# A change to a kernel

A Trainium2 kernel in Tile for eight cores. Each change is traced through the code before it is run; then its result is given, and at the end why.

## The reference

~~~python
import jax, jax.numpy as jnp
from jax import lax
import numpy as np
D_MODEL = 1024
BATCH = 1
SEQ = 1024
DEPTH = 1
HEAD_DIM = 64
H_GROUP = D_MODEL // 128
W_GROUP = H_GROUP * HEAD_DIM
N_GROUPS = 3
D_MIX = N_GROUPS * W_GROUP
D_IN = N_GROUPS * 4 * W_GROUP + H_GROUP
CHUNK = 64
N_LEFT_CHUNKS = 8
BAND = (N_LEFT_CHUNKS + 1) * CHUNK
REL_CLIP = 128
Q_BLOCK = 128
EPS = 1e-6
kernel_name = "hymba_style_sb_chunk_fox_hybrid"
def rmsnorm(x, g):
    xf = x.astype(jnp.float32)
    y = xf * lax.rsqrt(jnp.mean(xf * xf, axis=-1, keepdims=True) + EPS) * g.astype(jnp.float32)
    return y.astype(x.dtype)
def split_heads(t):
    b, s, _ = t.shape
    return t.reshape(b, s, H_GROUP, HEAD_DIM).transpose(0, 2, 1, 3)
def merge_heads(t):
    b, h, s, d = t.shape
    return t.transpose(0, 2, 1, 3).reshape(b, s, h * d)
def stick_breaking_attention(q, k, v):
    b, h, s, d = q.shape
    nb = s // Q_BLOCK
    scale = d ** -0.5
    qb = q.reshape(b, h, nb, Q_BLOCK, d).transpose(2, 0, 1, 3, 4)
    s_pos = jnp.arange(s)
    def block(args):
        qi, i = args
        t_pos = i * Q_BLOCK + jnp.arange(Q_BLOCK)
        z = jnp.einsum('bhqd,bhkd->bhqk', qi, k).astype(jnp.float32) * scale
        causal = s_pos[None, :] < t_pos[:, None]
        log_1m = jnp.where(causal, jax.nn.log_sigmoid(-z), 0.0)
        after = lax.cumsum(log_1m, axis=3, reverse=True) - log_1m
        w = jnp.where(causal, jnp.exp(jax.nn.log_sigmoid(z) + after), 0.0)
        return jnp.einsum('bhqk,bhkd->bhqd', w.astype(v.dtype), v)
    o = lax.map(block, (qb, jnp.arange(nb)))
    return o.transpose(1, 2, 0, 3, 4).reshape(b, h, s, d)
def chunked_relpos_attention(q, k, v, rel_bias):
    b, h, s, d = q.shape
    nc = s // CHUNK
    pad = N_LEFT_CHUNKS * CHUNK
    scale = d ** -0.5
    kp = jnp.pad(k, ((0, 0), (0, 0), (pad, 0), (0, 0)))
    vp = jnp.pad(v, ((0, 0), (0, 0), (pad, 0), (0, 0)))
    qc = q.reshape(b, h, nc, CHUNK, d).transpose(2, 0, 1, 3, 4)
    i_pos = jnp.arange(CHUNK)
    j_pos = jnp.arange(BAND)
    rel = i_pos[:, None] - j_pos[None, :] + pad
    bias = rel_bias[:, jnp.clip(rel, -REL_CLIP, REL_CLIP) + REL_CLIP].astype(jnp.float32)
    def block(args):
        qi, n = args
        kb = lax.dynamic_slice_in_dim(kp, n * CHUNK, BAND, axis=2)
        vb = lax.dynamic_slice_in_dim(vp, n * CHUNK, BAND, axis=2)
        z = jnp.einsum('bhqd,bhkd->bhqk', qi, kb).astype(jnp.float32) * scale + bias
        valid = (n * CHUNK - pad + j_pos) >= 0
        p = jax.nn.softmax(jnp.where(valid, z, -jnp.inf), axis=-1)
        return jnp.einsum('bhqk,bhkd->bhqd', p.astype(vb.dtype), vb)
    o = lax.map(block, (qc, jnp.arange(nc)))
    return o.transpose(1, 2, 0, 3, 4).reshape(b, h, s, d)
def forgetting_attention(q, k, v, log_f):
    b, h, s, d = q.shape
    nb = s // Q_BLOCK
    scale = d ** -0.5
    cum = lax.cumsum(log_f, axis=2)
    qb = q.reshape(b, h, nb, Q_BLOCK, d).transpose(2, 0, 1, 3, 4)
    cb = cum.reshape(b, h, nb, Q_BLOCK).transpose(2, 0, 1, 3)
    s_pos = jnp.arange(s)
    def block(args):
        qi, ci, i = args
        t_pos = i * Q_BLOCK + jnp.arange(Q_BLOCK)
        z = (jnp.einsum('bhqd,bhkd->bhqk', qi, k).astype(jnp.float32) * scale
             + ci[..., :, None] - cum[..., None, :])
        causal = s_pos[None, :] <= t_pos[:, None]
        p = jax.nn.softmax(jnp.where(causal, z, -jnp.inf), axis=-1)
        return jnp.einsum('bhqk,bhkd->bhqd', p.astype(v.dtype), v)
    o = lax.map(block, (qb, cb, jnp.arange(nb)))
    return o.transpose(1, 2, 0, 3, 4).reshape(b, h, s, d)
def hybrid_layer(x, norm_g, w_in, b_forget, q_norm_ch, k_norm_ch, q_norm_fox, k_norm_fox, rel_bias, w_out):
    h = rmsnorm(x, norm_g)
    proj = jnp.einsum('bsd,dp->bsp', h, w_in)
    split_points = [W_GROUP * (i + 1) for i in range(N_GROUPS * 4)]
    (q_sb, k_sb, v_sb, g_sb,
     q_ch, k_ch, v_ch, g_ch,
     q_fx, k_fx, v_fx, g_fx,
     f_logit) = jnp.split(proj, split_points, axis=-1)
    o_sb = stick_breaking_attention(split_heads(q_sb), split_heads(k_sb), split_heads(v_sb))
    o_ch = chunked_relpos_attention(rmsnorm(split_heads(q_ch), q_norm_ch),
                                    rmsnorm(split_heads(k_ch), k_norm_ch),
                                    split_heads(v_ch), rel_bias)
    log_f = jax.nn.log_sigmoid(f_logit.astype(jnp.float32) + b_forget.astype(jnp.float32))
    o_fx = forgetting_attention(rmsnorm(split_heads(q_fx), q_norm_fox),
                                rmsnorm(split_heads(k_fx), k_norm_fox),
                                split_heads(v_fx), log_f.transpose(0, 2, 1))
    mixed = jnp.concatenate([merge_heads(o_sb) * jax.nn.silu(g_sb),
                             merge_heads(o_ch) * jax.nn.silu(g_ch),
                             merge_heads(o_fx) * jax.nn.silu(g_fx)], axis=-1)
    return x + jnp.einsum('bsm,md->bsd', mixed, w_out)
def setup_float32(seed: int = 0) -> dict:
    key = jax.random.key(0)
    ks = jax.random.split(key, 10)
    f32 = jnp.float32
    x = jax.random.normal(ks[0], (BATCH, SEQ, D_MODEL), f32)
    norm_g = 1.0 + 0.02 * jax.random.normal(ks[1], (DEPTH, D_MODEL), f32)
    w_in = jax.random.normal(ks[2], (DEPTH, D_MODEL, D_IN), f32) * D_MODEL ** -0.5
    b_forget = 3.0 + 0.5 * jax.random.normal(ks[3], (DEPTH, H_GROUP), f32)
    q_norm_ch = 1.0 + 0.02 * jax.random.normal(ks[4], (DEPTH, HEAD_DIM), f32)
    k_norm_ch = 1.0 + 0.02 * jax.random.normal(ks[5], (DEPTH, HEAD_DIM), f32)
    q_norm_fox = 1.0 + 0.02 * jax.random.normal(ks[6], (DEPTH, HEAD_DIM), f32)
    k_norm_fox = 1.0 + 0.02 * jax.random.normal(ks[7], (DEPTH, HEAD_DIM), f32)
    rel_bias = 0.5 * jax.random.normal(ks[8], (DEPTH, H_GROUP, 2 * REL_CLIP + 1), f32)
    w_out = jax.random.normal(ks[9], (DEPTH, D_MIX, D_MODEL), f32) * D_MIX ** -0.5
    return {"x": x, "norm_g": norm_g, "w_in": w_in, "b_forget": b_forget,
            "q_norm_ch": q_norm_ch, "k_norm_ch": k_norm_ch,
            "q_norm_fox": q_norm_fox, "k_norm_fox": k_norm_fox,
            "rel_bias": rel_bias, "w_out": w_out}
def reference_float32(x, norm_g, w_in, b_forget, q_norm_ch, k_norm_ch, q_norm_fox, k_norm_fox, rel_bias, w_out):
    for l in range(DEPTH):
        x = hybrid_layer(x, norm_g[l], w_in[l], b_forget[l], q_norm_ch[l], k_norm_ch[l],
                         q_norm_fox[l], k_norm_fox[l], rel_bias[l], w_out[l])
    return x
_drawn_inputs = setup_float32
def setup_float32(seed=0):
    import zlib
    import numpy as np
    out = dict(_drawn_inputs(seed))
    spreads = {}
    factors = {'norm_g': 6.671,
     'q_norm_ch': 8.0,
     'k_norm_ch': 8.0,
     'q_norm_fox': 8.0,
     'k_norm_fox': 8.0,
     'rel_bias': 3.834}
    for name, (base, spread) in spreads.items():
        noise = np.random.default_rng([zlib.crc32(name.encode()), seed]).standard_normal(out[name].shape)
        drawn = base * np.exp(spread * noise) if base else spread * noise
        out[name] = __import__('jax').numpy.asarray(drawn.astype(out[name].dtype))
    for name, factor in factors.items():
        out[name] = (out[name] * factor).astype(out[name].dtype)
    return out
def setup_inputs():
    return {k: jnp.asarray(v).astype(jnp.bfloat16) for k, v in setup_float32(0).items()}
def reference(**inputs):
    out = reference_float32(**{k: v.astype(jnp.float32) for k, v in inputs.items()})
    return jax.tree.map(lambda v: v.astype(jnp.bfloat16), out)
~~~

## The kernel

This version passes the check below.

~~~python
import concourse.bass as bass
import concourse.tile as tile
from concourse import mybir
from concourse import replica_groups as rgs
BF = mybir.dt.bfloat16
FH = mybir.dt.float16
F32 = mybir.dt.float32
ALU = mybir.AluOpType
ACT = mybir.ActivationFunctionType
AX = mybir.AxisListType
NEG = -1.0e30
def input_shard_spec():
    return {}
def kernel(tc, ins, outs):
    nc = tc.nc
    x, w_in, w_out = ins["x"], ins["w_in"], ins["w_out"]
    out = outs[0]
    pid = nc.partition_id()
    S, D, NB = 1024, 1024, 8
    import contextlib
    with contextlib.ExitStack() as ctx:
        ctx.enter_context(nc.allow_non_contiguous_dma(reason="small strided parameter loads"))
        const = ctx.enter_context(tc.tile_pool(name="const", bufs=1))
        work = ctx.enter_context(tc.tile_pool(name="work", bufs=2))
        ps = ctx.enter_context(tc.tile_pool(name="ps", bufs=6, space=bass.MemoryType.PSUM))
        dram = ctx.enter_context(tc.tile_pool(name="dram", bufs=1, space=bass.MemoryType.DRAM))
        ET = mybir.EngineType
        MAN = {ET.Activation, ET.DVE, ET.PE, ET.Pool}
        ctx.enter_context(tc.manual_schedule(engines=MAN))
        def pst():
            return ps.tile([128, 512], F32, name="ps")
        def ptt(dt):
            return ps.tile([128, 1024], dt, name="pt", tag="pt", bufs=2)
        xall = const.tile([128, NB, D], BF, name="xall")
        xn = [xall[:, b, :] for b in range(NB)]
        wq = const.tile([128, 8, 129], BF, name="wq")
        wn = const.tile([128, 8, 256], BF, name="wn")
        wv = const.tile([128, 8, 384], BF, name="wv")
        def load_x(b, eng):
            eng.dma_start(out=xn[b], in_=x[0, b * 128:(b + 1) * 128, :])
        def load_w(dst, sec, n):
            col = pid * n + sec * 512
            nc.sync.dma_start(out=dst, in_=w_in[0, :, bass.ds(col, n)].rearrange("(k p) c -> p k c", p=128))
        gcol_b = const.tile([128, 8], BF, name="gcol_b")
        rb = const.tile([1, 257], BF, name="rb")
        load_x(0, nc.scalar)
        nc.scalar.dma_start(out=gcol_b[:], in_=ins["norm_g"][0, :].rearrange("(k p) -> p k", p=128))
        load_x(1, nc.scalar)
        load_x(2, nc.scalar)
        load_w(wq[:, :, 0:64], 0, 64)
        load_w(wq[:, :, 64:128], 1, 64)
        load_w(wq[:, :, 128:129], 12, 1)
        bfg_b = const.tile([128, 1], BF, name="bfg_b")
        nc.sync.dma_start(out=bfg_b[:], in_=ins["b_forget"][0:1, bass.ds(pid, 1)].to_broadcast([128, 1]))
        for b in range(3, 8):
            load_x(b, nc.sync)
        nc.sync.dma_start(out=rb[:], in_=ins["rel_bias"][0, bass.ds(pid, 1), :])
        for j, sec in enumerate((4, 5, 8, 9)):
            load_w(wn[:, :, 64 * j:64 * j + 64], sec, 64)
        gn_b = const.tile([128, 3], BF, name="gn_b")
        colv = lambda a: ins[a][0, :].rearrange("(p o) -> p o", o=1)
        nc.sync.dma_start(out=gn_b[0:64, 0:1], in_=colv("q_norm_ch"))
        nc.sync.dma_start(out=gn_b[64:128, 0:1], in_=colv("k_norm_ch"))
        nc.sync.dma_start(out=gn_b[0:64, 1:2], in_=colv("q_norm_fox"))
        nc.sync.dma_start(out=gn_b[0:64, 2:3], in_=colv("k_norm_fox"))
        for g in range(3):
            load_w(wv[:, :, 64 * g:64 * g + 64], 4 * g + 2, 64)
        for g in range(3):
            load_w(wv[:, :, 192 + 64 * g:192 + 64 * g + 64], 4 * g + 3, 64)
        def tri(name, dt, val_on, val_off, op, base, cm, step):
            t = const.tile([128, 128], dt, name=name)
            nc.gpsimd.memset(t[:], val_on)
            nc.gpsimd.affine_select(out=t[:], in_=t[:], pattern=[[step, 128]], compare_op=op,
                                    fill=val_off, base=base, channel_multiplier=cm)
            return t
        idb = tri("idb", BF, 1.0, 0.0, ALU.is_equal, 0, 1, -1)
        mhalf = const.tile([128, 4], F32, name="mhalf")
        nc.gpsimd.memset(mhalf[:], -0.5)
        warm = const.tile([128, 512], BF, name="warm")
        nc.vector.memset(warm[:], 0.0)
        idh = const.tile([128, 128], FH, name="idh")
        nc.vector.tensor_copy(idh[:], idb[:])
        gcol = const.tile([128, 8], F32, name="gcol")
        for _ in range(7):
            p = pst()
            nc.tensor.matmul(p[:], warm[:, 0:128], warm[:], start=True, stop=True)
        hT = const.tile([128, 8, S], BF, name="hT")
        ss = const.tile([128, 8], F32, name="ss")
        rr = const.tile([128, 8], F32, name="rr")
        rh = const.tile([128, 8], F32, name="rh")
        e64 = const.tile([128, 8], F32, name="e64")
        ms = const.tile([128, 8], F32, name="ms")
        def stats(b):
            sq = work.tile([128, D], BF, name="sqx")
            c = slice(b, b + 1)
            nc.scalar.activation(sq[:], xn[b], ACT.Square, accum_out=ss[:, c])
        def stats1(b):
            c = slice(b, b + 1)
            nc.gpsimd.tensor_scalar(ms[:, c], ss[:, c], 1.0 / D, 1e-6, op0=ALU.mult, op1=ALU.add)
            nc.gpsimd.tensor_tensor(rr[:, c], ms[:, c], mhalf[:, 0:1], op=ALU.pow)
        def stats2():
            nc.gpsimd.tensor_scalar(e64[:], ms[:], 64e-6, None, op0=ALU.mult)
            nc.gpsimd.tensor_scalar(rh[:], rr[:], 0.5, None, op0=ALU.mult)
        def xT(b):
            p = ptt(BF)
            for k in range(8):
                nc.tensor.transpose(p[:, k * 128:(k + 1) * 128], xn[b][:, k * 128:(k + 1) * 128], idb[:])
            nc.vector.tensor_copy(hT[:, :, b * 128:(b + 1) * 128], p[:].rearrange("p (k t) -> p k t", k=8))
        wqs = const.tile([128, 8, 129], FH, name="wqs")
        wns = const.tile([128, 8, 256], FH, name="wns")
        wvs = const.tile([128, 8, 384], FH, name="wvs")
        def scale_w(dst, src, ks=range(8), eng=None):
            for k in ks:
                if eng is None:
                    nc.vector.tensor_scalar(dst[:, k, :], src[:, k, :], gcol[:, k:k + 1], None, op0=ALU.mult)
                else:
                    eng.activation(dst[:, k, :], src[:, k, :], ACT.Copy, scale=gcol[:, k:k + 1])
        qk = {n: const.tile([66, S], FH, name=n) for n in ("qS", "kS", "qC", "kC", "qF", "kF")}
        qS, kS, qC, kC, qF, kF = (qk[n] for n in ("qS", "kS", "qC", "kC", "qF", "kF"))
        nS = [const.tile([128, 128], FH, name=f"nS{b}") for b in range(2)]
        fb = const.tile([128, 8], F32, name="fb")
        fl = const.tile([128, 8], F32, name="fl")
        bfg = const.tile([128, 1], F32, name="bfg")
        vv = const.tile([128, 8, 3, 64], BF, name="vv")
        sg = const.tile([128, 8, 192], F32, name="sg")
        pS = {}
        def proj_sb(b):
            p = pst()
            for k in range(8):
                nc.tensor.matmul(p[:, 0:129], hT[:, k, b * 128:(b + 1) * 128], wqs[:, k, :],
                                 start=(k == 0), stop=(k == 7))
            n = work.tile([128, 128], FH, name="nS", bufs=4)
            nc.vector.tensor_scalar(n[:], p[:, 0:128], rr[:, b:b + 1], None, op0=ALU.mult)
            nc.scalar.activation(fb[:, b:b + 1], p[:, 128:129], ACT.Identity, scale=rr[:, b:b + 1], bias=bfg[:])
            pS[b] = n
        def sb_T(b):
            pt = pst()
            pv_ = pt[:].bitcast(FH) if hasattr(pt[:], "bitcast") else pt[:]
            for j in range(2):
                nc.tensor.transpose(pv_[:, j * 128:(j + 1) * 128], pS[b + j][:], idh[:])
            cs = slice(b * 128, (b + 2) * 128)
            nc.vector.tensor_scalar(qS[0:64, cs], pv_[0:64, 0:256], 0.125, None, op0=ALU.mult)
            nc.scalar.activation(kS[0:64, cs], pv_[64:128, 0:256], ACT.Copy)
        pre = const.tile([128, 8], F32, name="fpre")
        zero8 = const.tile([128, 8], F32, name="zero8")
        def fox_scan():
            nc.scalar.activation(fl[:], fb[:], ACT.Softplus, scale=-1.0)
            nc.vector.memset(pre[:, 0:1], 0.0)
            nc.vector.tensor_tensor_scan(pre[:, 1:8], fl[:, 0:7], zero8[:, 0:7], 0.0, op0=ALU.add, op1=ALU.add)
        def fox_cum():
            p = pst()
            nc.tensor.matmul(p[:, 0:8], ucum[:], fl[:], start=True, stop=False)
            nc.tensor.matmul(p[:, 0:8], onesf[:], pre[:], start=False, stop=True)
            nc.vector.tensor_copy(nn[:, :, 258], p[:, 0:8])
            nc.vector.tensor_tensor(nn[:, :, 259], p[:, 0:8], nn[:, :, 258], op=ALU.subtract)
        st = {}
        nn = const.tile([128, 8, 260], FH, name="nn")
        def proj_norm(b):
            p = pst()
            for k in range(8):
                nc.tensor.matmul(p[:, 0:256], hT[:, k, b * 128:(b + 1) * 128], wns[:, k, :],
                                 start=(k == 0), stop=(k == 7))
            sq = work.tile([128, 256], F32, name="sqh")
            nc.scalar.activation(sq[:], p[:, 0:256], ACT.Square)
            st["q", b] = (p, sq)
        def norm_red(b):
            p, sq = st["q", b]
            r = work.tile([128, 8], F32, name="rsh", bufs=4)
            nc.vector.tensor_reduce(r[:, 0:4], sq[:].rearrange("p (g c) -> p g c", g=4), axis=AX.X, op=ALU.add)
            nc.gpsimd.tensor_scalar(r[:, 4:8], r[:, 0:4], e64[:, b:b + 1], None, op0=ALU.add)
            nc.gpsimd.tensor_tensor(r[:, 4:8], r[:, 4:8], mhalf[:], op=ALU.pow)
            st["n", b] = (p, r)
        def norm_mul(b):
            p, r = st["n", b]
            n = nn[:, b, :]
            bc = lambda c: r[:, c:c + 2].unsqueeze(2).to_broadcast([128, 2, 64])
            nc.vector.tensor_tensor(n[:, 0:128].rearrange("p (g c) -> p g c", g=2),
                                    p[:, 0:128].rearrange("p (g c) -> p g c", g=2), bc(4), op=ALU.mult)
            nc.vector.tensor_tensor(n[:, 128:260].rearrange("p (g c) -> p g c", g=2)[:, :, 0:64],
                                    p[:, 128:256].rearrange("p (g c) -> p g c", g=2), bc(6), op=ALU.mult)
        pN = {}
        def norm_T(b):
            n = nn[:, b, :]
            j = b % 2
            if j == 0:
                pN[b // 2] = (ptt(FH), ptt(FH))
            pc, pf = pN[b // 2]
            nc.tensor.transpose(pc[:, j * 128:(j + 1) * 128], n[:, 0:128], idh[:])
            nc.tensor.transpose(pf[0:66, j * 128:(j + 1) * 128], n[:, 128:194], idh[:])
            nc.tensor.transpose(pf[0:66, 256 + j * 128:256 + (j + 1) * 128], n[:, 194:260], idh[:])
        def norm_ev(b):
            pc, pf = pN[b // 2]
            cs = slice((b - 1) * 128, (b + 1) * 128)
            nc.scalar.activation(qC[0:64, cs], pc[0:64, 0:256], ACT.Copy, scale=gn[0:64, 0:1])
            nc.scalar.activation(kC[0:64, cs], pc[64:128, 0:256], ACT.Copy, scale=gn[64:128, 0:1])
            nc.vector.tensor_scalar(qF[:, cs], pf[0:66, 0:256], gn[0:66, 1:2], None, op0=ALU.mult)
            nc.vector.tensor_scalar(kF[:, cs], pf[0:66, 256:512], gn[0:66, 2:3], None, op0=ALU.mult)
        def proj_v(b):
            p = pst()
            for k in range(8):
                nc.tensor.matmul(p[:, 0:384], hT[:, k, b * 128:(b + 1) * 128], wvs[:, k, :],
                                 start=(k == 0), stop=(k == 7))
            nc.vector.tensor_scalar(vv[:, b, :, :].rearrange("p g c -> p (g c)"), p[:, 0:192], rr[:, b:b + 1], None,
                                    op0=ALU.mult)
            gr = work.tile([128, 192], F32, name="gr", bufs=3)
            nc.scalar.activation(gr[:], p[:, 192:384], ACT.Copy, scale=rh[:, b:b + 1])
            st["g", b] = gr
        def gate(b):
            gr = st["g", b]
            th = work.tile([128, 192], F32, name="th")
            nc.scalar.activation(th[:], gr[:], ACT.Tanh)
            nc.vector.scalar_tensor_tensor(sg[:, b, :], th[:], 1.0, gr[:], op0=ALU.add, op1=ALU.mult)
        def c0_of(hf, kb):
            return max(0, kb * 128 - hf * 512)
        nkb = lambda hf: 4 * hf + 4
        lp, ap_ = {}, {}
        for hf in range(2):
            lp[hf] = const.tile([128, nkb(hf), 512], BF, name=f"lp{hf}")
            ap_[hf] = const.tile([128, nkb(hf), 512], BF, name=f"ap{hf}")
        wsb = ap_
        def sb_soft(hf, kb):
            c0 = c0_of(hf, kb)
            p = pst()
            q0 = hf * 512
            nc.tensor.matmul(p[:, c0:512], kS[:, kb * 128:(kb + 1) * 128], qS[:, q0 + c0:q0 + 512],
                             start=True, stop=True)
            nc.scalar.activation(lp[hf][:, kb, c0:512], p[:, c0:512], ACT.Softplus)
            nc.scalar.activation(ap_[hf][:, kb, c0:512], p[:, c0:512], ACT.Softplus, scale=-1.0)
            if kb >= 4 * hf:
                d = lp[hf][:, kb, c0:c0 + 128]
                nc.gpsimd.affine_select(out=d, in_=d, pattern=[[1, 128]], compare_op=ALU.is_gt,
                                        fill=0.0, base=0, channel_multiplier=-1)
        sufs = {hf: const.tile([128, nkb(hf), 512], BF, name=f"suf{hf}") for hf in range(2)}
        def sb_suf(hf, kb):
            if kb == 0:
                return
            ns = sufs[hf]
            c0 = c0_of(hf, kb)
            if kb == nkb(hf) - 1:
                nc.vector.tensor_copy(ns[:, kb, c0:512], lp[hf][:, kb, c0:512])
            else:
                cp = c0_of(hf, kb + 1)
                nc.vector.tensor_tensor(ns[:, kb, cp:512], ns[:, kb + 1, cp:512], lp[hf][:, kb, cp:512], op=ALU.add)
                if cp > c0:
                    nc.vector.tensor_copy(ns[:, kb, c0:cp], lp[hf][:, kb, c0:cp])
        def sb_w(hf, kb):
            last = kb == nkb(hf) - 1
            c0 = c0_of(hf, kb)
            p = pst()
            nc.tensor.matmul(p[:, c0:512], idb[:], ap_[hf][:, kb, c0:512], start=True, stop=False)
            nc.tensor.matmul(p[:, c0:512], ustr[:], lp[hf][:, kb, c0:512], start=False, stop=last)
            if not last:
                cp = c0_of(hf, kb + 1)
                nc.tensor.matmul(p[:, cp:512], onesb[:], sufs[hf][:, kb + 1, cp:512], start=False, stop=True)
            nc.scalar.activation(wsb[hf][:, kb, c0:512], p[:, c0:512], ACT.Exp, scale=-1.0)
            if kb >= 4 * hf:
                d = wsb[hf][:, kb, c0:c0 + 128]
                nc.gpsimd.affine_select(out=d, in_=d, pattern=[[1, 128]], compare_op=ALU.is_gt,
                                        fill=0.0, base=0, channel_multiplier=-1)
        def chunks_of(i, fox):
            if fox:
                return [list(range(c, min(c + 4, i + 1))) for c in range(0, i + 1, 4)]
            lo = max(0, i - 4)
            if i - lo == 4:
                return [[lo], list(range(lo + 1, i + 1))]
            return [list(range(lo, i + 1))]
        def att_z(i, fox):
            kt, qt = (kF, qF) if fox else (kC, qC)
            ch = chunks_of(i, fox)
            m = work.tile([128, 4], F32, name="mx", bufs=6)
            tiles = []
            for ci, bl in enumerate(ch):
                n = len(bl) * 128
                p = pst()
                adds = []
                for j, kb in enumerate(bl):
                    d = i - kb
                    cs = slice(j * 128, (j + 1) * 128)
                    if fox:
                        if d == 0:
                            adds.append((cs, idb[:], mc_qk[:]))
                    elif d == 1:
                        adds.append((slice(j * 128, (j + 2) * 128), idh[:], bb[:]))
                    elif d == 0 and j == 0:
                        adds.append((cs, idh[:], bb[:, 128:256]))
                    elif d == 4:
                        adds.append((cs, idb[:], mh4[:]))
                nc.tensor.matmul(p[:, 0:n], qt[:, i * 128:(i + 1) * 128], kt[:, bl[0] * 128:bl[0] * 128 + n],
                                 start=True, stop=not adds)
                for ai, (cs, l, r) in enumerate(adds):
                    nc.tensor.matmul(p[:, cs], l, r, start=False, stop=ai == len(adds) - 1)
                nc.vector.tensor_reduce(m[:, ci:ci + 1], p[:, 0:n], axis=AX.X, op=ALU.max, negate=True)
                tiles.append((p, n))
            if len(ch) == 2:
                nc.vector.tensor_tensor(m[:, 0:1], m[:, 0:1], m[:, 1:2], op=ALU.min)
            st[i, fox] = (m, tiles)
        den = const.tile([128, 8, 2], F32, name="den")
        def att_e(i, fox):
            m, tiles = st[i, fox]
            pr = work.tile([128, 1024], BF, name="pr", bufs=3)
            d = den[:, i, (1 if fox else 0):(2 if fox else 1)]
            o = 0
            for ci, (p, n) in enumerate(tiles):
                acc = d if ci == 0 else m[:, 2:3]
                nc.scalar.activation(pr[:, o:o + n], p[:, 0:n], ACT.Exp, bias=m[:, 0:1], accum_out=acc)
                o += n
            st["e", i, fox] = (pr, o, m, len(tiles))
        def att_t(i, fox):
            pr, o, m, nt = st["e", i, fox]
            d = den[:, i, (1 if fox else 0):(2 if fox else 1)]
            pt = ptt(BF)
            for j in range(o // 128):
                nc.tensor.transpose(pt[:, j * 128:(j + 1) * 128], pr[:, j * 128:(j + 1) * 128], idb[:])
            if nt == 2:
                nc.vector.tensor_tensor(d, d, m[:, 2:3], op=ALU.add)
            nc.vector.reciprocal(d, d)
            pT = work.tile([128, 1024], BF, name="pT", bufs=4)
            if fox:
                nc.vector.tensor_copy(pT[:, 0:o], pt[:, 0:o])
            else:
                nc.scalar.activation(pT[:, 0:o], pt[:, 0:o], ACT.Copy)
            st[i, fox] = pT
        PIECES = [[4, 5], [6, 7], [2, 3], [0, 1]]
        piece_of = {i: (pi, pc.index(i)) for pi, pc in enumerate(PIECES) for i in pc}
        mixed = [const.tile([128, len(pc), 192], BF, name=f"mixed{pi}") for pi, pc in enumerate(PIECES)]
        def pv(i):
            hf = i // 4
            late = i < 3
            if not late:
                for g in range(2):
                    gg = sg[:, i, 64 + 64 * g:128 + 64 * g]
                    nc.gpsimd.tensor_scalar(gg, gg, den[:, i, g:g + 1], None, op0=ALU.mult)
            cs = slice((i - 4 * hf) * 128, (i + 1 - 4 * hf) * 128)
            p = pst()
            for kb in range(i + 1):
                nc.tensor.matmul(p[:, 0:64], wsb[hf][:, kb, cs], vv[:, kb, 0, :], start=(kb == 0), stop=(kb == i))
            for fox in (False, True):
                pT = st[i, fox]
                lo = 0 if fox else max(0, i - 4)
                oc = slice(128, 192) if fox else slice(64, 128)
                for kb in range(lo, i + 1):
                    nc.tensor.matmul(p[:, oc], pT[:, (kb - lo) * 128:(kb - lo + 1) * 128],
                                     vv[:, kb, 2 if fox else 1, :], start=(kb == lo), stop=(kb == i))
            pi, j = piece_of[i]
            if late:
                nc.vector.tensor_tensor(mixed[pi][:, j, 0:64], p[:, 0:64], sg[:, i, 0:64], op=ALU.mult)
                for g in range(2):
                    c = slice(64 + 64 * g, 128 + 64 * g)
                    nc.vector.scalar_tensor_tensor(mixed[pi][:, j, c], p[:, c], den[:, i, g:g + 1], sg[:, i, c],
                                                   op0=ALU.mult, op1=ALU.mult)
            else:
                nc.vector.tensor_tensor(mixed[pi][:, j, :], p[:, 0:192], sg[:, i, :], op=ALU.mult)
        wo = const.tile([128, 12, D], BF, name="wo")
        ng = [8 // len(pc) for pc in PIECES]
        xr = [const.tile([128, 1024 // g], BF, name=f"xr{pi}") for pi, g in enumerate(ng)]
        recv = [const.tile([16 * len(pc), 8, 192], BF, name=f"recv{pi}") for pi, pc in enumerate(PIECES)]
        oall = [xall[:, pc[0]:pc[0] + len(pc), :].rearrange("p a n -> p (a n)").rearrange("p (r f) -> p r f", r=8)
                for pc in PIECES]
        RG = [list(range(8))]
        def late_loads():
            for g in range(3):
                for b2 in range(2):
                    i0 = 3 * b2 + g
                    t0, h = i0 // 2, i0 % 2
                    src = w_out[0, g * 512:(g + 1) * 512, :].rearrange("(a b c) n -> b c a n", b=2, c=64)
                    nc.sync.dma_start(out=wo[h * 64:h * 64 + 64, t0:t0 + 10:3, :], in_=src[b2])
            for pi, pc in enumerate(PIECES):
                w = 1024 // ng[pi]
                n = 16 * len(pc)
                for g in range(ng[pi]):
                    xs = x[0, pc[0] * 128:(pc[-1] + 1) * 128, g * w:(g + 1) * w].rearrange("(m r) f -> r m f", r=8)
                    nc.sync.dma_start(out=xr[pi][g * n:(g + 1) * n, :],
                                      in_=xs[bass.ds(pid, 1)].rearrange("o m f -> (o m) f"))
        def exchange(pi):
            with tc.collective(replica_groups=RG, shared_outs=[recv[pi][:]], sems=1, stream=f"a{pi}") as cc:
                (s0,) = cc.sems
                inc = cc.remote_dma_broadcast_einops(recv[pi][:], mixed[pi][:], remote_sem=s0,
                                                     rearrange="R (p S) b f -> S (b p) R f", sizes={"S": 8})
                cc.wait_inc(s0, inc, acquire=[recv[pi][:]])
        mTs = {}
        def out_T(pi):
            M = 16 * len(PIECES[pi])
            rv = recv[pi][:].rearrange("p r f -> p (r f)")
            mTs[pi] = []
            for h in range(2):
                p = ptt(BF)
                mT = const.tile([128, 6, M], BF, name=f"mT{pi}{h}")
                for t in range(6):
                    c = (6 * h + t) * 128
                    nc.tensor.transpose(p[:, t * M:(t + 1) * M], rv[:, c:c + 128], idb[0:M, 0:M])
                if h == 0:
                    nc.vector.tensor_copy(mT[:].rearrange("p t m -> p (t m)"), p[:, 0:6 * M])
                else:
                    nc.scalar.activation(mT[:].rearrange("p t m -> p (t m)"), p[:, 0:6 * M], ACT.Copy)
                mTs[pi].append(mT)
        def out_proj(pi):
            M = 16 * len(PIECES[pi])
            G, W = ng[pi], 1024 // ng[pi]
            ob = const.tile([128, W], BF, name=f"ob{pi}")
            pp = pst()
            for t in range(12):
                for n in range(G):
                    nc.tensor.matmul(pp[M * n:M * n + M, 0:W], mTs[pi][t // 6][:, t % 6, :], wo[:, t, n * W:(n + 1) * W],
                                     start=(t == 0), stop=(t == 11), tile_position=(0, M * n))
            nc.vector.tensor_tensor(ob[:], pp[:, 0:W], xr[pi][:], op=ALU.add)
            return ob
        def gather(pi, ob):
            with tc.collective(replica_groups=RG, shared_outs=[oall[pi]], sems=1, stream=f"g{pi}") as cc:
                (s1,) = cc.sems
                for arm in tc.SwitchCoreId([ET.Pool], n=128):
                    rank = arm.logical % 8
                    base = arm.logical - rank
                    phys = [rgs.logical_to_physical_core_id(base + r, arm.node_id_4) for r in range(8)]
                    to = rgs.PhysicalAddress.from_phys(phys[0], node_id=arm.node_id_4)
                    masks = [rgs.get_dma_mask_from_physical(p, phys[0]) for p in phys]
                    cc.remote_dma(oall[pi][:, rank, :], ob[:], remote_sem=s1, pid=to.pnc, routing_id=to.rid,
                                  dma_engine_mask=masks[rank])
                    if rank == 0:
                        cc.wait_inc(s1, sum(bin(m).count("1") for m in masks), acquire=[oall[pi]])
            pc = PIECES[pi]
            W = 1024 // ng[pi]
            n = 16 * len(pc)
            for g in range(ng[pi]):
                eng = nc.sync if g % 2 == 0 or pi < len(PIECES) - 1 else nc.scalar
                eng.dma_start(out=out[0, pc[0] * 128:(pc[-1] + 1) * 128, g * W:(g + 1) * W]
                              .rearrange("(m r) f -> m r f", r=8),
                              in_=oall[pi][g * n:(g + 1) * n, :, :])
        def ctri(t, val_on, val_off, op, base, cm, step):
            nc.gpsimd.memset(t[:], val_on)
            nc.gpsimd.affine_select(out=t[:], in_=t[:], pattern=[[step, 128]], compare_op=op,
                                    fill=val_off, base=base, channel_multiplier=cm)
        ustr = const.tile([128, 128], BF, name="ustr")
        ucum = const.tile([128, 128], F32, name="ucum")
        onesf = const.tile([128, 128], F32, name="onesf")
        onesb = const.tile([128, 128], BF, name="onesb")
        flip = const.tile([128, 128], FH, name="flip")
        mc_qk = const.tile([128, 128], BF, name="mc_qk")
        mh4 = const.tile([128, 128], BF, name="mh4")
        gn = const.tile([128, 3], F32, name="gn")
        rbc = const.tile([1, 1], F32, name="rbc")
        ext = const.tile([1, 512], FH, name="ext")
        extd = dram.tile([1, 512], FH, name="extd")
        tt = const.tile([128, 256], FH, name="tt")
        bb = const.tile([128, 256], FH, name="bb")
        nc.vector.memset(ext[:], 0.0)
        for n in ("qS", "kS", "qC", "kC"):
            nc.vector.memset(qk[n][64:66, :], 0.0)
        build = [
            lambda: ctri(ustr, 1.0, 0.0, ALU.is_gt, 0, 1, -1),
            lambda: ctri(ucum, 1.0 / 64, 0.0, ALU.is_ge, 0, -1, 1),
            lambda: (nc.gpsimd.memset(onesf[:], 1.0 / 64), nc.gpsimd.memset(onesb[:], 1.0)),
            lambda: nc.gpsimd.memset(nn[:, :, 192:194], 64.0),
            lambda: nc.gpsimd.memset(gn[64:66, 1:3], 1.0),
            lambda: ctri(flip, 1.0, 0.0, ALU.is_equal, -127, 1, 1),
            lambda: ctri(mc_qk, 0.0, NEG, ALU.is_ge, 0, 1, -1),
            lambda: (nc.gpsimd.memset(mh4[:], 0.0), nc.gpsimd.memset(mh4[64:128, 0:64], NEG)),
        ]
        def load_bias():
            nc.vector.tensor_copy(rbc[:], rb[:, 256:257])
            nc.vector.tensor_scalar(ext[:, 0:257], rb[:], rbc[:], None, op0=ALU.subtract)
            nc.sync.dma_start(out=extd[:], in_=ext[:])
            e0 = extd[0:1, 1:2]
            nc.sync.dma_start(out=tt[:], in_=bass.AP(tensor=e0.tensor, offset=e0.offset, ap=[[1, 128], [1, 256]]))
        def build_bb():
            p = pst()
            nc.tensor.matmul(p[:, 0:128], tt[:, 128:256], flip[:], start=True, stop=True)
            nc.tensor.matmul(p[:, 128:256], tt[:, 0:128], flip[:], start=True, stop=True)
            nc.vector.tensor_copy(bb[:], p[:, 0:256])
            nc.vector.memset(bb[0:64, 192:256], -60000.0)
        def gains():
            nc.vector.tensor_copy(gn[0:64, 0:2], gn_b[0:64, 0:2])
            nc.vector.tensor_scalar(gn[64:128, 0:1], gn_b[64:128, 0:1], 8.0, None, op0=ALU.mult)
            nc.vector.tensor_scalar(gn[0:64, 2:3], gn_b[0:64, 2:3], 8.0, None, op0=ALU.mult)
        soft0 = [(0, kb) for kb in range(3, -1, -1)]
        soft1 = [(1, kb) for kb in range(7, -1, -1)]
        scr = const.tile([1, 2], F32, name="scr")
        for b in range(4):
            stats(b)
        for b in range(8):
            xT(b)
            stats1(b)
            build[b]()
            if b + 4 < 8:
                stats(b + 4)
            if b == 1:
                nc.vector.tensor_copy(gcol[:], gcol_b[:])
                scale_w(wqs, wq)
                nc.vector.tensor_copy(bfg[:], bfg_b[:])
            if b == 3:
                nc.scalar.activation(scr[:, 0:1], bfg[0:1, :], ACT.Softplus)
            if b >= 2:
                proj_sb(b - 2)
            if b in (5, 7):
                sb_T(b - 5)
        stats2()
        proj_sb(6)
        proj_sb(7)
        scale_w(wns, wn)
        sb_soft(*soft0[0])
        sb_soft(*soft0[1])
        sb_T(4)
        proj_norm(0)
        norm_red(0)
        sb_T(6)
        load_bias()
        late_loads()
        nc.vector.memset(zero8[:], 0.0)
        gains()
        fox_scan()
        proj_norm(1)
        norm_red(1)
        sb_soft(*soft0[2])
        sb_soft(*soft0[3])
        fox_cum()
        pend = []
        for u in range(2, 10):
            norm_mul(u - 2)
            if u < 8:
                proj_norm(u)
            norm_T(u - 2)
            sb_soft(*soft1[u - 2])
            if u == 7:
                build_bb()
            if u == 9:
                nc.scalar.activation(scr[:, 1:2], scr[:, 0:1], ACT.Exp)
            if u % 2 == 1:
                norm_ev(u - 2)
            if u < 8:
                norm_red(u)
            for h in pend:
                sb_suf(*h)
            pend = [soft1[u - 2]]
        scale_w(wvs, wv)
        units = [(i, fox) for i in (4, 5, 6, 7, 3, 2, 1, 0) for fox in (False, True)]
        V = lambda b: (lambda: proj_v(b))
        W = lambda hf, kb: (lambda: sb_w(hf, kb))
        G = lambda b: (lambda: gate(b))
        P = lambda i: (lambda: pv(i))
        X = lambda pi: (lambda: exchange(pi))
        def OM(pi):
            return lambda: gather(pi, out_proj(pi))
        OT = lambda pi: (lambda: out_T(pi))
        U = lambda: [sb_suf(*h) for h in soft0]
        fill = {
            0: [W(1, 7), W(1, 6), W(1, 5), W(1, 4)],
            1: [W(1, 3), W(1, 2), V(0), V(1)],
            2: [G(0), G(1), W(1, 1), W(1, 0), V(2), V(4)],
            3: [G(2), G(4), V(3)],
            4: [G(3), P(4), V(5), U],
            5: [G(5), V(6)],
            6: [P(5), X(0), G(6), V(7)],
            7: [P(6), G(7), W(0, 3), W(0, 2)],
            8: [W(0, 1), W(0, 0), OT(0)],
            9: [P(7), X(1), OM(0)],
            10: [],
            11: [P(3)],
            12: [],
            13: [P(2), X(2), OT(1)],
            14: [OM(1)],
            15: [P(1)],
        }
        att_z(*units[0])
        for u, un in enumerate(units):
            att_e(*un)
            if u == 0:
                for f in fill[u]:
                    f()
            if u + 1 < len(units):
                att_z(*units[u + 1])
            if u > 0:
                for f in fill[u]:
                    f()
            att_t(*un)
        pv(0)
        exchange(3)
        out_T(2)
        OM(2)()
        out_T(3)
        OM(3)()
~~~

## The check

Each version is built for the chip and then run in the instruction-level simulator with its race detector on. The run must end, and the outputs must be finite and agree with the reference within bounds. A version can fail by a data race, a semaphore race, a deadlock, NaN or inf, wrong values, a read of memory that it has not written, or a refusal by the build. The simulator fills memory that was never written with NaN and refuses most reads of bytes that still belong to an earlier tile. Tile gives a tile its slot at its first write; tiles of one tag take their slots in the order in which the code first writes them, while other ready work may be reordered; a deadlock over slots is found when the kernel is built. The race detector takes semaphore waits and drains, with what follows from them, as order. Queue order serves between TensorE's matmuls and transposes, except in the row-tile case below; on another engine it does not order a compute instruction's write after an earlier compute instruction's read, whatever the distance. It also counts as data races, when nothing orders them, two engines on one PSUM bank and 32-partition quadrant, reads included; two matmuls from different row tiles of one tiling mode into one bank and quadrant; and two Pool instructions in which different Q7 cores both read or both write the same 16 partitions, the cores being counted from each operand's start partition. A wait on an engine's compute instruction covers its earlier compute instructions. Most reads of SBUF or PSUM bytes last written under another tensor's name are refused, padding included.

## Change 1, to the kernel above

~~~diff
--- before.py
+++ after.py
@@ -139,7 +139,7 @@
             for j in range(2):
                 nc.tensor.transpose(pv_[:, j * 128:(j + 1) * 128], pS[b + j][:], idh[:])
             cs = slice(b * 128, (b + 2) * 128)
-            nc.vector.tensor_scalar(qS[0:64, cs], pv_[0:64, 0:256], 0.125, None, op0=ALU.mult)
+            nc.vector.tensor_scalar(qS[0:64, cs], pv_[0:64, 0:256], -0.125, None, op0=ALU.mult)
             nc.scalar.activation(kS[0:64, cs], pv_[64:128, 0:256], ACT.Copy)
         pre = const.tile([128, 8], F32, name="fpre")
         zero8 = const.tile([128, 8], F32, name="zero8")
@@ -151,10 +151,10 @@
             p = pst()
             nc.tensor.matmul(p[:, 0:8], ucum[:], fl[:], start=True, stop=False)
             nc.tensor.matmul(p[:, 0:8], onesf[:], pre[:], start=False, stop=True)
-            nc.vector.tensor_copy(nn[:, :, 258], p[:, 0:8])
-            nc.vector.tensor_tensor(nn[:, :, 259], p[:, 0:8], nn[:, :, 258], op=ALU.subtract)
+            nc.vector.tensor_copy(nn[:, :, 256], p[:, 0:8])
+            nc.vector.tensor_tensor(nn[:, :, 257], p[:, 0:8], nn[:, :, 256], op=ALU.subtract)
         st = {}
-        nn = const.tile([128, 8, 260], FH, name="nn")
+        nn = const.tile([128, 8, 258], FH, name="nn")
         def proj_norm(b):
             p = pst()
             for k in range(8):
@@ -173,11 +173,9 @@
         def norm_mul(b):
             p, r = st["n", b]
             n = nn[:, b, :]
-            bc = lambda c: r[:, c:c + 2].unsqueeze(2).to_broadcast([128, 2, 64])
-            nc.vector.tensor_tensor(n[:, 0:128].rearrange("p (g c) -> p g c", g=2),
-                                    p[:, 0:128].rearrange("p (g c) -> p g c", g=2), bc(4), op=ALU.mult)
-            nc.vector.tensor_tensor(n[:, 128:260].rearrange("p (g c) -> p g c", g=2)[:, :, 0:64],
-                                    p[:, 128:256].rearrange("p (g c) -> p g c", g=2), bc(6), op=ALU.mult)
+            nc.vector.tensor_tensor(n[:, 0:256].rearrange("p (g c) -> p g c", g=4),
+                                    p[:, 0:256].rearrange("p (g c) -> p g c", g=4),
+                                    r[:, 4:8].unsqueeze(2).to_broadcast([128, 4, 64]), op=ALU.mult)
         pN = {}
         def norm_T(b):
             n = nn[:, b, :]
@@ -186,14 +184,14 @@
                 pN[b // 2] = (ptt(FH), ptt(FH))
             pc, pf = pN[b // 2]
             nc.tensor.transpose(pc[:, j * 128:(j + 1) * 128], n[:, 0:128], idh[:])
-            nc.tensor.transpose(pf[0:66, j * 128:(j + 1) * 128], n[:, 128:194], idh[:])
-            nc.tensor.transpose(pf[0:66, 256 + j * 128:256 + (j + 1) * 128], n[:, 194:260], idh[:])
+            nc.tensor.transpose(pf[0:64, j * 128:(j + 1) * 128], n[:, 128:192], idh[:])
+            nc.tensor.transpose(pf[0:66, 256 + j * 128:256 + (j + 1) * 128], n[:, 192:258], idh[:])
         def norm_ev(b):
             pc, pf = pN[b // 2]
             cs = slice((b - 1) * 128, (b + 1) * 128)
             nc.scalar.activation(qC[0:64, cs], pc[0:64, 0:256], ACT.Copy, scale=gn[0:64, 0:1])
             nc.scalar.activation(kC[0:64, cs], pc[64:128, 0:256], ACT.Copy, scale=gn[64:128, 0:1])
-            nc.vector.tensor_scalar(qF[:, cs], pf[0:66, 0:256], gn[0:66, 1:2], None, op0=ALU.mult)
+            nc.vector.tensor_scalar(qF[0:64, cs], pf[0:64, 0:256], gn[0:64, 1:2], None, op0=ALU.mult)
             nc.vector.tensor_scalar(kF[:, cs], pf[0:66, 256:512], gn[0:66, 2:3], None, op0=ALU.mult)
         def proj_v(b):
             p = pst()
@@ -213,24 +211,22 @@
         def c0_of(hf, kb):
             return max(0, kb * 128 - hf * 512)
         nkb = lambda hf: 4 * hf + 4
-        lp, ap_ = {}, {}
+        lp, wsb = {}, {}
         for hf in range(2):
-            lp[hf] = const.tile([128, nkb(hf), 512], BF, name=f"lp{hf}")
-            ap_[hf] = const.tile([128, nkb(hf), 512], BF, name=f"ap{hf}")
-        wsb = ap_
+            lp[hf] = const.tile([128, nkb(hf), 512], FH, name=f"lp{hf}")
+            wsb[hf] = const.tile([128, nkb(hf), 512], BF, name=f"wsb{hf}")
         def sb_soft(hf, kb):
             c0 = c0_of(hf, kb)
             p = pst()
             q0 = hf * 512
             nc.tensor.matmul(p[:, c0:512], kS[:, kb * 128:(kb + 1) * 128], qS[:, q0 + c0:q0 + 512],
                              start=True, stop=True)
-            nc.scalar.activation(lp[hf][:, kb, c0:512], p[:, c0:512], ACT.Softplus)
-            nc.scalar.activation(ap_[hf][:, kb, c0:512], p[:, c0:512], ACT.Softplus, scale=-1.0)
+            nc.scalar.activation(lp[hf][:, kb, c0:512], p[:, c0:512], ACT.Softplus, scale=-1.0)
             if kb >= 4 * hf:
                 d = lp[hf][:, kb, c0:c0 + 128]
                 nc.gpsimd.affine_select(out=d, in_=d, pattern=[[1, 128]], compare_op=ALU.is_gt,
                                         fill=0.0, base=0, channel_multiplier=-1)
-        sufs = {hf: const.tile([128, nkb(hf), 512], BF, name=f"suf{hf}") for hf in range(2)}
+        sufs = {hf: const.tile([128, nkb(hf), 512], FH, name=f"suf{hf}") for hf in range(2)}
         def sb_suf(hf, kb):
             if kb == 0:
                 return
@@ -247,8 +243,10 @@
             last = kb == nkb(hf) - 1
             c0 = c0_of(hf, kb)
             p = pst()
-            nc.tensor.matmul(p[:, c0:512], idb[:], ap_[hf][:, kb, c0:512], start=True, stop=False)
-            nc.tensor.matmul(p[:, c0:512], ustr[:], lp[hf][:, kb, c0:512], start=False, stop=last)
+            q0 = hf * 512
+            nc.tensor.matmul(p[:, c0:512], kS[:, kb * 128:(kb + 1) * 128], qS[:, q0 + c0:q0 + 512],
+                             start=True, stop=False)
+            nc.tensor.matmul(p[:, c0:512], uinc[:], lp[hf][:, kb, c0:512], start=False, stop=last)
             if not last:
                 cp = c0_of(hf, kb + 1)
                 nc.tensor.matmul(p[:, cp:512], onesb[:], sufs[hf][:, kb + 1, cp:512], start=False, stop=True)
@@ -429,10 +427,10 @@
             nc.gpsimd.memset(t[:], val_on)
             nc.gpsimd.affine_select(out=t[:], in_=t[:], pattern=[[step, 128]], compare_op=op,
                                     fill=val_off, base=base, channel_multiplier=cm)
-        ustr = const.tile([128, 128], BF, name="ustr")
+        uinc = const.tile([128, 128], FH, name="uinc")
         ucum = const.tile([128, 128], F32, name="ucum")
         onesf = const.tile([128, 128], F32, name="onesf")
-        onesb = const.tile([128, 128], BF, name="onesb")
+        onesb = const.tile([128, 128], FH, name="onesb")
         flip = const.tile([128, 128], FH, name="flip")
         mc_qk = const.tile([128, 128], BF, name="mc_qk")
         mh4 = const.tile([128, 128], BF, name="mh4")
@@ -446,10 +444,10 @@
         for n in ("qS", "kS", "qC", "kC"):
             nc.vector.memset(qk[n][64:66, :], 0.0)
         build = [
-            lambda: ctri(ustr, 1.0, 0.0, ALU.is_gt, 0, 1, -1),
+            lambda: ctri(uinc, 1.0, 0.0, ALU.is_ge, 0, 1, -1),
             lambda: ctri(ucum, 1.0 / 64, 0.0, ALU.is_ge, 0, -1, 1),
             lambda: (nc.gpsimd.memset(onesf[:], 1.0 / 64), nc.gpsimd.memset(onesb[:], 1.0)),
-            lambda: nc.gpsimd.memset(nn[:, :, 192:194], 64.0),
+            lambda: nc.gpsimd.memset(qF[64:66, :], 64.0),
             lambda: nc.gpsimd.memset(gn[64:66, 1:3], 1.0),
             lambda: ctri(flip, 1.0, 0.0, ALU.is_equal, -127, 1, 1),
             lambda: ctri(mc_qk, 0.0, NEG, ALU.is_ge, 0, 1, -1),
@@ -513,24 +511,35 @@
         sb_soft(*soft0[3])
         fox_cum()
         pend = []
-        for u in range(2, 10):
-            norm_mul(u - 2)
+        todo = list(soft1)
+        for u in range(2, 9):
             if u < 8:
                 proj_norm(u)
-            norm_T(u - 2)
-            sb_soft(*soft1[u - 2])
-            if u == 7:
-                build_bb()
-            if u == 9:
+            if u >= 3:
+                norm_mul(u - 3)
+                norm_T(u - 3)
+            now = [todo.pop(0) for _ in range(0 if u == 8 else 2 if u in (5, 7) else 1)]
+            for h in now:
+                sb_soft(*h)
+            if u == 8:
                 nc.scalar.activation(scr[:, 1:2], scr[:, 0:1], ACT.Exp)
-            if u % 2 == 1:
-                norm_ev(u - 2)
             if u < 8:
                 norm_red(u)
+            if u == 5:
+                build_bb()
+            if u >= 3 and (u - 3) % 2 == 1:
+                norm_ev(u - 3)
             for h in pend:
                 sb_suf(*h)
-            pend = [soft1[u - 2]]
-        scale_w(wvs, wv)
+            pend = now
+            if u >= 5:
+                scale_w(wvs, wv, range(2 * u - 10, 2 * u - 8))
+        norm_mul(6)
+        norm_mul(7)
+        def NT():
+            norm_T(6)
+            norm_T(7)
+            norm_ev(7)
         units = [(i, fox) for i in (4, 5, 6, 7, 3, 2, 1, 0) for fox in (False, True)]
         V = lambda b: (lambda: proj_v(b))
         W = lambda hf, kb: (lambda: sb_w(hf, kb))
@@ -542,8 +551,8 @@
         OT = lambda pi: (lambda: out_T(pi))
         U = lambda: [sb_suf(*h) for h in soft0]
         fill = {
-            0: [W(1, 7), W(1, 6), W(1, 5), W(1, 4)],
-            1: [W(1, 3), W(1, 2), V(0), V(1)],
+            0: [NT, W(1, 7), W(1, 6), W(1, 5), W(1, 4)],
+            1: [W(1, 3), W(1, 2), V(1)],
             2: [G(0), G(1), W(1, 1), W(1, 0), V(2), V(4)],
             3: [G(2), G(4), V(3)],
             4: [G(3), P(4), V(5), U],
@@ -559,6 +568,7 @@
             14: [OM(1)],
             15: [P(1)],
         }
+        proj_v(0)
         att_z(*units[0])
         for u, un in enumerate(units):
             att_e(*un)
~~~

### Trace

1. Hunks in order.
- `sb_T`: the qS factor becomes -0.125.
- `fox_cum` and `nn`: columns 258/259 become 256/257, and width 260 becomes 258.
- `norm_mul`: one four-group multiply replaces two.
- `norm_T`: the q transpose covers 64 columns, and the k transpose covers 192:258.
- `norm_ev`: qF is written on rows 0:64 only.
- `lp`, `sufs`, `onesb` and the new `uinc` are FH; `wsb` is its own BF tile, and `ap_` is gone.
- `sb_soft`: one Softplus with scale -1.
- `sb_w`: the first matmul recomputes kS by qS, and `uinc` replaces `ustr`.
- `build`: `uinc` uses is_ge, and qF[64:66] is set to 64.
- The middle loop is re-timed, `scale_w(wvs, wv)` is spread over it, `NT` is added, and `proj_v(0)` moves ahead of the attention loop.

2. Signs. qS now holds -q/8, so the `sb_soft` product is p = -z. `ACT.Softplus, scale=-1.0` gives softplus(z), which is minus log_1m, as before. Every reader of qS is `sb_soft` or `sb_w`, and both are changed.

3. Algebra of `sb_w`. The old exponent was softplus(-z) + strict suffix sum of softplus(z). The new one is -z + inclusive suffix sum. Since softplus(-z) = softplus(z) - z, they match wherever the key is causal. `uinc` with `ALU.is_ge, 0, 1, -1` keeps row >= column, so the diagonal is in. As lhsT, output row s sums rows j >= s. This is correct for causal entries.

4. Non-causal entries of the diagonal blocks. There `sb_soft` fills `lp` with 0 where key >= query. For such an entry every later key in the block is also non-causal, and later blocks contribute nothing in those query columns: with cp = c0+128, `sufs` touches only columns from cp. What does p hold there? Exactly -z, with nothing compensating. Then `nc.scalar.activation(wsb[hf][:, kb, c0:512], p[:, c0:512], ACT.Exp, scale=-1.0)` computes exp(z). In the old form it was exp(-softplus(-z)), at most 1.

5. Size of z. `factors` multiplies norm_g by 6.671, so h has spread about 6.67. w_in has spread 1/32 over 1024 inputs, so q_sb and k_sb elements have spread about 6.67; this group has no q/k norm. A dot over 64 has spread 6.67 * 6.67 * 8 = 356, and times 0.125 that is about 44.5. The fp32 exp overflows above about 88.7, near two spreads. Each head has eight diagonal blocks with 8256 masked entries each, about 66 thousand, of which roughly 2% exceed the bound. So more than a thousand infinities per core are written to `wsb`.

6. Does something remove them? `affine_select(... fill=0.0 ...)` on `d` overwrites positions failing `is_gt`, which are exactly these, before `pv` reads them. If it selects by position, the output is finite. But the Exp result itself is infinite in SBUF, and the select reads it. The check counts inf on the way as a failure. The passing code keeps its masks finite (NEG = -1e30, -60000.0) and had exponents at or below zero here.

7. Precision of causal weights. `lp` in FH near 44 has a step of 1/32, so a rounding error up to 0.016 in the exponent; near 100 it is 0.03. It now meets an fp32 -z, where formerly `ap_` was accurate. Weights vary by a percent or so in one of three groups. Suffix sums reach hundreds or a few thousand at most, inside fp16 range. This is a modest risk for wrong values.

8. Fox rows. nn[192:256] is k, 256/257 the cumulative pair; the transpose of 192:258 puts them in rows 64 and 65 of pf, scaled by gn[64:66, 2:3] = 1. qF[64:66] is 64, set once by Pool, and `norm_ev` leaves it alone. `ucum` carries 1/64, so the product restores the sum. pf[0:64, 0:256] is fully written before its read. `fox_cum` writes 256/257 ahead of every `norm_T`.

9. Loop by hand. u=2: proj_norm(2), no norm_mul, one soft. u=3: proj_norm(3), norm_mul(0), norm_T(0). u=4: norm_T(1), norm_ev(1). u=6: norm_ev(3). u=8: norm_mul(5), norm_T(5), norm_ev(5). Soft counts are 1,1,1,2,1,2,0, sum 8, so `todo` empties exactly. The pairs popped at u=7, (1,1) and (1,0), get `sb_suf` at u=8. `scale_w` covers k = 0..7 in pairs over u = 5..8, before `proj_v(0)`.

10. Slots. At proj_norm(u) the live norm tiles are u-3 to u, four of the six `ps` slots, leaving two for the soft tiles, which free after their Softplus. Could a seventh tile be forced onto proj_norm(0)'s slot? Slots come from a free pool, so sb_T(6)'s or a soft slot serves. `rsh` has 4: norm_red(u) follows norm_mul(u-3), so at most three are still live. `sqh` has 2 and is consumed in the same trip.

11. `pt` tag, two slots: each pair's pc and pf are freed by norm_ev before the next pair. `NT` runs norm_T(6), norm_T(7), norm_ev(7) before att_t(0) asks for one. The first unit, (4, False), reads blocks 0..4, finished by norm_ev(5). Unit 1 likewise; block 6 is first read after `NT`.

12. `proj_v(0)` writes vv[:,0] and `gr`; V(1) takes a second `gr`, and G(0), G(1) follow before V(2). Three buffers suffice. `bb` built at u=5 precedes its first reader.

13. Operands and space. All three `sb_w` matmuls pair FH with FH; rows 64:66 of kS and qS are zeroed. The Exp no longer overwrites `ap_`, and `wsb` takes `ap_`'s size. `lp` and `sufs` keep two bytes per element and `nn` shrinks, so space is not strained. qF[64:66] is touched by Pool once, disjoint from the Vector writes on rows 0:64.

14. Weighing. Schedule, slots and fox layout close. The fault certain on every schedule is step 5: exp of a positive, uncompensated z in the masked half of the diagonal blocks overflows to inf, although a later fill clears it. The forecast is that inf on the way is met first; if only final outputs were examined, the version would probably pass, with a small precision risk.

Verdict before the run: it produces NaN or inf (chance of passing: 20 in 100).

### Result

The version produced NaN or inf.

~~~text
concourse.bass_interp.WorkerFailure: Worker process crashed during simulation: 1 (exit code 1), 2 (exit code 1), 3 (exit code 1), 4 (exit code 1), 5 (exit code 1), 6 (exit code 1), 7 (exit code 1), 8 (exit code 1)
Worker 1 raised bass_rust.NonfiniteError: dt.float32@ps_810_set+384:[[512, 128], [1, 128]]_acted has 202 nonfinite elements, 1.23291015625%
(The other workers' errors are in this exception's `raised`, and on stderr.)
~~~

## Trying a fix

Steps 4 and 5 found this. In `ps_810`, offset 384 with 128 columns is the diagonal block of `W(1, 7)`, the first `sb_w`; 202 of 16384 elements are 1.2329 percent. The masked half, diagonal included, needs a large positive term before `ACT.Exp`.

~~~diff
--- before.py
+++ after.py
@@ -247,4 +247,6 @@
             nc.tensor.matmul(p[:, c0:512], kS[:, kb * 128:(kb + 1) * 128], qS[:, q0 + c0:q0 + 512],
                              start=True, stop=False)
+            if kb >= 4 * hf:
+                nc.tensor.matmul(p[:, c0:c0 + 128], idb[:], msb[:], start=False, stop=False)
             nc.tensor.matmul(p[:, c0:512], uinc[:], lp[hf][:, kb, c0:512], start=False, stop=last)
             if not last:
@@ -429,4 +431,5 @@
                                     fill=val_off, base=base, channel_multiplier=cm)
         uinc = const.tile([128, 128], FH, name="uinc")
+        msb = const.tile([128, 128], BF, name="msb")
         ucum = const.tile([128, 128], F32, name="ucum")
         onesf = const.tile([128, 128], F32, name="onesf")
@@ -451,5 +454,5 @@
             lambda: nc.gpsimd.memset(gn[64:66, 1:3], 1.0),
             lambda: ctri(flip, 1.0, 0.0, ALU.is_equal, -127, 1, 1),
-            lambda: ctri(mc_qk, 0.0, NEG, ALU.is_ge, 0, 1, -1),
+            lambda: (ctri(mc_qk, 0.0, NEG, ALU.is_ge, 0, 1, -1), ctri(msb, -NEG, 0.0, ALU.is_ge, 0, 1, -1)),
             lambda: (nc.gpsimd.memset(mh4[:], 0.0), nc.gpsimd.memset(mh4[64:128, 0:64], NEG)),
         ]
~~~

Where key >= query the sum becomes about 1e30, so Exp with scale -1 gives 0; causal entries gain 0, and their exponent stays near or above zero. The extra matmul lies inside the open group on its own columns. The tile adds 256 bytes per partition, against roughly 12 thousand spare. The remaining risks are the fp16 rounding of `lp`, up to 0.016 for sums near 44, and a race that the crash hid. Chance of passing: 85 in 100.

The patched version passed the check.

The run confirms that the overflow is gone and that no further fault stops this check; the patched version was not run on a chip. The patch cures the fault, since no infinity is formed, and gives up no part of the change. It costs the `msb` tile and one matmul per diagonal block. The `affine_select` after the Exp is left in, though it now writes zeros over zeros. The attribution to `W(1, 7)` rests on code order, as `W(0, 3)` also has c0 = 384.

## Why change 1 failed

The check lists NaN or inf as a failure, and the message shows that it is raised at the activation's own result, even if that is overwritten later. An exponent that can overflow must therefore be bounded before the exponential, for example by a mask or by its own form. In the first kernel `ap_` held softplus(-z) in the masked entries too, so the exponential stayed at or below 1 there.

On a chip these entries would be overwritten by position, so only the checker objects.

The trace in hindsight. The forecast was right. Steps 4 to 6 decided it, and they hold.

The "roughly 2%" of step 5 compares with 202 / 8256 = 2.4% in the one block reported. Its total over eight blocks was not observed, since the simulation stopped at this block.

The result bears out step 6, that an infinity overwritten later counts, and settles the doubt that step 14 left about it. The patched version keeps the FH `lp` of step 7, so that precision doubt is settled within the check's bounds.

To carry over. When an exponent is rewritten as a cancelling sum, evaluate it on the masked entries too, where the cancelling term has been zeroed. A mask applied after the exponential leaves an overflow that this check reports.
